# A change to a kernel

A Trainium2 kernel in Tile. Each change is traced through the code before it is run; then its result is given, and at the end why.

## The inputs

From the reference program:

~~~python
D_MODEL = 1024
BATCH = 1
SEQ = 256
DEPTH = 2
GRID_W = 64
CTX_LEN = 256
N_MIXERS = 2
N_RET_LAYERS = (DEPTH + 1) // 2
N_DIFF_LAYERS = DEPTH // 2
RET_HEADS = 4
RET_DK = D_MODEL // RET_HEADS
RET_DV = 2 * RET_DK
RET_CHUNK = 128
RET_IN = 2 * RET_HEADS * RET_DK + 3 * RET_HEADS * RET_DV
DIFF_HEADS = 8
DIFF_D = D_MODEL // (2 * DIFF_HEADS)
DIFF_Q_BLOCK = 128
FFN_HIDDEN = ((8 * D_MODEL // 3 + 127) // 128) * 128
CONV_W = 3
ROPE_BASE = 10000.0
EPS = 1e-6
DEPTH_2 = 1
HEAD_DIM = 64
N_HEADS_A = 8
N_HEADS_B = 8
D_A = N_HEADS_A * HEAD_DIM
D_B = N_HEADS_B * HEAD_DIM
N_IDX_HEADS = 8
IDX_DIM = 64
D_RNN = 512
N_RNN_BLOCKS = 8
RNN_BLOCK = D_RNN // N_RNN_BLOCKS
CONV_WIDTH = 4
LRU_C = 8.0
D_FF = 4 * D_MODEL
MOBA_BLOCK = 256
MOBA_TOPK = 3
DSA_MAX_TOPK = 256
Q_BLOCK = 128
N_BUCKETS = 32
MAX_DISTANCE = 128
N_BRANCHES = 3
N_ATTN_HEADS = N_HEADS_A + N_HEADS_B
NEG = -1e30
D_IN = sum(IN_SPLITS)
IN_OFFSETS = tuple(int(o) for o in np.cumsum(IN_SPLITS)[:-1])
def setup_inputs(seed=0):
    out = dict(first_inputs(seed))
    for name, value in second_inputs(seed + 1).items():
        if name != "x":
            out[name + "_2"] = value
    return out
def setup_inputs(seed=0):
    import zlib
    import numpy as np
    out = dict(_drawn_inputs(seed))
    spreads = {}
    factors = {'diff_lq1': 2.963,
     'diff_lk1': 4.29,
     'diff_lq2': 2.922,
     'diff_lk2': 3.953,
     'ffn_conv_b': 5.168,
     'b_r_2': 8.0,
     'b_i_2': 4.522}
    for name, (base, spread) in spreads.items():
        noise = np.random.default_rng([zlib.crc32(name.encode()), seed]).standard_normal(out[name].shape)
        drawn = base * np.exp(spread * noise) if base else spread * noise
        out[name] = __import__('jax').numpy.asarray(drawn.astype(out[name].dtype))
    for name, factor in factors.items():
        out[name] = (out[name] * factor).astype(out[name].dtype)
    return out
~~~

## The kernel

This version passes the check below. Parts that the changes do not touch are left out, as marked.

~~~python
# ... lines 1 to 5 stand in the diff
from concourse import mybir
from concourse._compat import with_exitstack
F32 = mybir.dt.float32
F32R = mybir.dt.float32r
F16 = mybir.dt.float16
AF = mybir.ActivationFunctionType
ALU = mybir.AluOpType
AX = mybir.AxisListType
P = 128
D = 1024
KC = 8
# ... lines 17 to 19 left out
LAM_INIT = 0.8 - 0.6 * math.exp(-0.3)
NEG = -1e30
CTX, X = 0, 1
DEBUG = {}
@with_exitstack
def block_kernel(ctx: ExitStack, tc: tile.TileContext, A, out):
    nc = tc.nc
    V, S, G, T = nc.vector, nc.scalar, nc.gpsimd, nc.tensor
    cst = ctx.enter_context(tc.tile_pool(name="cst", bufs=1))
    sp = ctx.enter_context(tc.tile_pool(name="sp", bufs=2))
    psp = ctx.enter_context(tc.tile_pool(name="psp", bufs=2, space=bass.MemoryType.PSUM))
    dp = ctx.enter_context(tc.tile_pool(name="dp", bufs=1, space=bass.MemoryType.DRAM))
# ... lines 32 to 35 left out
    def big(shape, dt=F32):
        return sp.tile(shape, dt, tag="big", bufs=14, name=nm("big"))
    def mid(shape, dt=F32):
        return sp.tile(shape, dt, tag="mid", bufs=4, name=nm("mid"))
    def sml(shape, dt=F32):
        n = 1
        for d in shape[1:]:
            n *= d
        if n <= 256:
            return sp.tile(shape, dt, tag="s1", bufs=5, name=nm("s1"))
        return sp.tile(shape, dt, tag="sml", bufs=4, name=nm("sml"))
    def tiny(shape, dt=F32):
        return sp.tile(shape, dt, tag="tiny", bufs=6, name=nm("tiny"))
    def junk():
        return sp.tile([P, 512], F32, tag="junk", bufs=1, name=nm("junk"))
    def bank():
        return psp.tile([P, 512], F32, tag="ps", bufs=2, name=nm("ps"))
    def nbank():
        return psp.tile([P, 512], F32, tag="nr", bufs=2, name=nm("nr"))
    def abank():
        return psp.tile([P, 512], F32, tag="at", bufs=4, name=nm("at"))
    def const(name, shape, dt=F32, make=None):
        t = cst.tile(shape, dt, name=name) if make is None else make(shape, dt)
        nc.sync.dma_start(t, A[name])
        return t
    def ph_a(shape, dt=F32):
        return sp.tile(shape, dt, tag="ph_a", bufs=1, name=nm("ph_a"))
    def ph_b(shape, dt=F32):
        return sp.tile(shape, dt, tag="ph_b", bufs=1, name=nm("ph_b"))
    def dump(key, ap):
        if key in DEBUG:
# ... lines 67 to 72 stand in the diff
        return st
    def split_w(st, half):
        hl = sp.tile([P, 2, 1024], F32R, tag="hl", bufs=5, name=nm("hl"))
        src = st[:, 1024 * half:1024 * half + 1024]
        S.activation(hl[:, 0, :], src, AF.Copy)
        V.tensor_tensor(hl[:, 1, :], src, f32(hl[:, 0, :]), op=ALU.subtract)
        return hl
    def wchunks(src):
        st = load_w(src)
        return [split_w(st, 0), split_w(st, 1)]
    def mm3(o, lh, ll, rh, rl, start, stop):
# ... lines 84 to 91 stand in the diff
        r = tiny([P, width])
        G.tensor_tensor(r, v, nhalf[:, 0:width], op=ALU.pow)
        return r
    def rms2(halves, n):
        ss = tiny([P, 2])
        for i in range(2):
            S.activation(junk()[:, 0:halves[i].shape[-1]], halves[i], AF.Square, scale=n ** -0.5,
                         accum_out=ss[:, i:i + 1])
# ... lines 100 to 126 stand in the diff
        gb = bg[:, 0, :]
        V.scalar_tensor_tensor(gb, pa, a_ind[:, g:g + 1], gb, op0=ALU.add, op1=ALU.add)
        V.tensor_tensor(gb, gb, bg[:, 1, :], op=ALU.mult)
        pt = nbank()
        for q in range(4):
            T.transpose(pt[:, 128 * q:128 * q + 128], gb[:, 128 * q:128 * q + 128], ident)
        vt = cst.tile([P, 2, 4, 4], F32, name=f"vec{l}{g}")
        V.tensor_copy(vt, pt.rearrange("p (q j r) -> p r j q", q=4, j=4, r=32)[:, 0:2])
        vec[l, g] = vt.rearrange("p s j q -> p s (j q)")
        if g > 0:
            j0 = 0 if g == 1 else 2
            for s in range(2):
                for j in range(2):
                    r = 32 * (j0 + j) + s
                    nc.sync.dma_start(grow[l, g - 1, s:s + 1, 512 * j:512 * j + 512], gb[r:r + 1, :])
    def ada_v(l, g):
        streams = (CTX, X) if l == 0 or g == 0 else (X,)
        pa = nbank()
        for half in range(2):
            acc = big([P, 2, 1024])
            for k in range(KC):
                t = mid([P, 1024])
                nc.sync.dma_start(t, A["ada_w"][(l * 3 + g) * 8 + k][:, 1024 * half:1024 * half + 1024])
                for s in streams:
                    if k == 0:
                        V.tensor_scalar(acc[:, s, :], t, cs[:, k, s:s + 1], None, op0=ALU.mult)
# ... lines 153 to 160 stand in the diff
                    T.matmul(pa[r:r + 32, :], sel[:, s, :], acc[:, s, 512 * j:512 * j + 512],
                             start=(i == 0), stop=(i == len(streams) - 1))
            if half == 0:
                yield
        ada_finish(l, g, pa)
        yield
    def gate_row(l, g, s):
        t = mid([P, D])
# ... lines 169 to 183 stand in the diff
            xn = sml([P, 4, 128])
            xf = xn.rearrange("p q t -> p (q t)")
            src = hs[:, tb, 512 * half:512 * half + 512]
            if half == 0:
                V.tensor_scalar(xf, src, r, None, op0=ALU.mult)
            else:
                S.activation(xf, src, AF.Copy, scale=r)
            pt = bank_of()
# ... lines 192 to 194 left out
    def scale_shift(o, i, k, scale_of, shift_of, on_act):
        if shift_of is None:
            if on_act:
                S.activation(o, i, AF.Copy, scale=scale_of(k))
            else:
                V.tensor_scalar(o, i, scale_of(k), None, op0=ALU.mult)
        elif on_act:
            S.activation(o, i, AF.Identity, bias=shift_of(k), scale=scale_of(k))
        else:
            V.tensor_scalar(o, i, scale_of(k), shift_of(k), op0=ALU.mult, op1=ALU.add)
    def norm_to_T(hs, scale_of, shift_of):
        uh = big([P, KC, 256], F32R)
        ul = big([P, KC, 256], F32R)
        def emit(tb, half, pt, u):
            for q in range(4):
                scale_shift(u[:, q, :], pt[:, 128 * q:128 * q + 128], 4 * half + q, scale_of, shift_of, q % 2 == 1)
            oh = uh[:, 4 * half:4 * half + 4, 128 * tb:128 * tb + 128]
            ol = ul[:, 4 * half:4 * half + 4, 128 * tb:128 * tb + 128]
            S.activation(oh, u, AF.Copy)
            V.tensor_tensor(ol, u, f32(oh), op=ALU.subtract)
        return lambda tb: norm_tb(hs, tb, emit), (uh, ul)
    def mod_T(l, which, s):
        if which == 0:
            v = vec[l, 0]
            return norm_to_T(h[s], lambda k: v[:, s, 8 + k:9 + k], lambda k: v[:, s, k:k + 1])
        v1, v2 = vec[l, 1], vec[l, 2]
        return norm_to_T(h[s], lambda k: v2[:, s, k:k + 1], lambda k: v1[:, s, 8 + k:9 + k])
# ... lines 222 to 229 left out
    SKEW = 4
    def rows_out(*args):
        for _ in rows_gen(*args):
            pass
    def rows_gen(srcs, nk, lhs, done, skew=0):
# ... lines 235 to 241 left out
        for src in srcs:
# ... lines 243 to 251 left out
        done(0, acc[0])
        for k, hl in late:
            step(k, 1, hl)
            yield
        done(1, acc[1])
    def rows_mm3(o, xh, xl, wh, wl, start, stop):
# ... lines 258 to 263 stand in the diff
        for j in range(NPAIR):
            if j % 4 == 0:
                hid.append(big([P, min(4, NPAIR - j), 2, 256], F32R))
# ... lines 267 to 272 stand in the diff
                    cch = (c0, c1)[k // 4]
                    o = 256 * (k % 4) + 128 * part
                    mm3(pv[:, 256 * part:256 * part + 256], cch[:, 0, o:o + 128], cch[:, 1, o:o + 128],
                        uh[:, k, :], ul[:, k, :], k == 0, k == KC - 1)
            t = sml([P, 256])
            V.tensor_scalar(t, pv[:, 256:512], cw[:, 1:2], cw[:, 3:4], op0=ALU.mult, op1=ALU.add)
# ... lines 279 to 282 left out
            S.activation(hd[:, 0, :], t, AF.Copy)
            V.tensor_tensor(hd[:, 1, :], t, f32(hd[:, 0, :]), op=ALU.subtract)
        g_t = gate_row(l, 2, s)
        def done(tb, banks):
            residual(h[s], tb, banks, g_t)
            nxt(tb)
# ... lines 289 to 341 stand in the diff
        S.dma_start(fcw[l], A["ffn_conv"][l])
    e_tab = const("e_tab", [P, 2, 512], F16, ph_b)
# ... lines 344 to 357 stand in the diff
        for _ in range(n):
            while more_ada:
                try:
                    next(more_ada[0])
                    break
                except StopIteration:
                    more_ada.pop(0)
    PSEG = {0: {0: [(0, 0, 0, 512)], 1: [(512, 128, 0, 384)], 2: [(896, 256, 0, 256)], 3: [(1152, 384, 0, 128)]},
            1: {0: [(0, 0, 384, 128), (128, 256, 128, 256)], 1: [(384, 0, 256, 256), (640, 256, 0, 256)],
                2: [(896, 256, 384, 128)], 3: [(1024, 256, 256, 256)]}}
    def pcol(d, jb, qb):
        for (c, p0, m0, w) in PSEG[d][jb]:
# ... lines 370 to 397 stand in the diff
            dump("q0", qk[:, 0])
        gtab = mid([P, 2, 512])
        for d in range(2):
            S.activation(gtab[:, d, :], e_tab[:, d, :], AF.Exp, scale=lg[:, 4 * d + hd:4 * d + hd + 1])
            o = 384 * d
            V.tensor_tensor(gtab[:, d, o:o + 128], gtab[:, d, o:o + 128], tri[:, d, :], op=ALU.mult)
# ... lines 404 to 411 stand in the diff
                pb = bank()
                for k in range(KC):
                    o = 512 * (k % 2)
# ... lines 415 to 426 stand in the diff
                return pp[d][:, part, c:c + w]
            o = 384 * d + c - 896
            return pp[2][:, part, o:o + w]
        for jb in range(4):
            pb = abank()
# ... lines 432 to 435 left out
            for d in range(2):
                for (c, p0, m0, w) in PSEG[d][jb]:
                    t = sml([P, 512])
                    V.scalar_tensor_tensor(t[:, 0:w], pb[:, p0:p0 + w], 1.0 / 16.0,
                                           gtab[:, d, m0:m0 + w], op0=ALU.mult, op1=ALU.mult)
# ... lines 441 to 451 stand in the diff
            for d in range(2):
                js = [(jb, pcol(d, jb, qb)) for jb in range(4) if pcol(d, jb, qb) is not None]
                for i, (jb, c) in enumerate(js):
                    rows_mm3(ob[d], pslice(d, c, 128, 0), pslice(d, c, 128, 1), vh[:, jb, :], vl[:, jb, :],
                             i == 0, i == len(js) - 1)
                S.activation(junk(), ob[d], AF.Square, scale=512 ** -0.5, accum_out=ss[:, d:d + 1])
            v = tiny([P, 2])
            V.tensor_scalar(v, ss, EPS, None, op0=ALU.add)
            r = power(v, 2)
            for d in range(2):
                V.scalar_tensor_tensor(sg[d][:, qb, :], ob[d], r[:, d:d + 1], sg[d][:, qb, :],
                                       op0=ALU.mult, op1=ALU.mult)
            G.tensor_tensor(sg[0][:, qb, :], sg[0][:, qb, :], sg[1][:, qb, :], op=ALU.add)
# ... lines 465 to 471 stand in the diff
        pt = nbank()
        for q in range(4):
            T.transpose(pt[:, 128 * q:128 * q + 128], src[:, 128 * q:128 * q + 128], ident)
        ptv = pt.rearrange("p (q t) -> p q t", q=4)
        k0 = 4 * (hd % 2)
# ... lines 477 to 479 left out
        V.tensor_tensor(ol, ptv, f32(oh), op=ALU.subtract)
    for s in (CTX, X):
        yT_r[s] = ([big([P, 8, 256], F32R) for _ in range(2)], [big([P, 8, 256], F32R) for _ in range(2)])
        for tb in range(2):
            yt = big([P, NH - 1, 512])
            nc.sync.dma_start(yt, yscr[2 * s + tb].rearrange("h p f -> p h f"))
            for hd in range(NH - 1):
                y_feat(s, tb, hd, yt[:, hd, :])
# ... lines 488 to 494 stand in the diff
        h[s] = big([P, 2, D])
        nc.sync.dma_start(h[s], A["ctx" if s == CTX else "x"])
        def done(tb, banks):
            residual(h[s], tb, banks, g_t)
# ... lines 499 to 527 stand in the diff
        uh, ul = u
        for tb in range(2):
            cs_ = slice(128 * tb, 128 * tb + 128)
            pb = bank()
            for k in range(KC):
# ... lines 533 to 538 stand in the diff
        pt = nbank()
        for q in range(4):
            T.transpose(pt[:, 128 * q:128 * q + 128], t[:, 128 * q:128 * q + 128], ident)
        S.activation(dst[:, :, pos:pos + 128], pt.rearrange("p (q t) -> p q t", q=4), AF.Copy)
    def evac_k_ctx(g):
# ... lines 544 to 550 stand in the diff
            t = sml([P, 8, 64])
            V.tensor_tensor(t, pb.rearrange("p (s e) -> p s e", s=8),
                            dcos[:, tb:tb + 1, :].to_broadcast([P, 8, 64]), op=ALU.mult)
            t2 = sml([P, 8, 2, 2, 16])
            pv = pb.rearrange("p (s a b e) -> p s a b e", s=8, a=2, b=2)
            sn = dsin[:, tb, :].rearrange("p (a b e) -> p a b e", a=2, b=2)
            for a in range(2):
                for b in range(2):
                    V.tensor_tensor(t2[:, :, a, b, :], pv[:, :, a, 1 - b, :],
                                    sn[:, a:a + 1, b, :].to_broadcast([P, 8, 16]), op=ALU.mult)
# ... lines 561 to 589 stand in the diff
        e, pT = [un[:, 0, :], un[:, 1, :]], un[:, 2, :]
        y, y2 = un[:, 3, 0:128], un[:, 3, 128:256]
# ... lines 592 to 594 left out
        for sb in range(2):
# ... lines 596 to 604 left out
        V.tensor_scalar(e[1], e[1], r2, None, op0=ALU.mult)
        V.scalar_tensor_tensor(e[0], e[0], rz[:, 0:1], e[1], op0=ALU.mult, op1=ALU.add)
        yield
        pt = nbank()
# ... lines 609 to 617 left out
        V.tensor_scalar(v, ss, EPS, None, op0=ALU.add)
# ... lines 619 to 627 left out
    def pipeline(units):
        live = []
        units = list(units)
        while units or live:
            if units:
                live.append(units.pop(0))
            for u in list(live):
                try:
                    next(u)
                except StopIteration:
                    live.remove(u)
            yield
    def weave(*gens):
        gens = [list(g) for g in gens]
        while gens:
            for g in list(gens):
                for _ in range(g[1]):
                    try:
                        next(g[0])
                    except StopIteration:
                        gens.remove(g)
                        break
    def run(gen):
        for _ in gen:
            pass
# ... lines 653 to 673 stand in the diff
    uh, ul = uT
    bias = [big([P, 8, 256]) for _ in range(2)]
    a = bscr[:, :, :]
    for i in range(2):
        nc.sync.dma_start(bias[i], bass.AP(tensor=a.tensor, offset=a.offset + 127 + i * 8 * P * 383,
                                           ap=[[382, P], [P * 383, 8], [1, 256]]))
    def projT(i, evac):
        c0, c1 = wchunks(A["mix_in"][i])
        pb = bank()
        for m in range(2):
            for k in range(KC):
                cch = (c0, c1)[k // 4]
# ... lines 686 to 693 left out
    def projR512(i, dst):
        ch = wchunks(A["mix_in"][i]) + wchunks(A["mix_in"][i + 1])
        for tb in range(2):
# ... lines 697 to 709 left out
    pb = bank()
    for k in range(KC):
        cch, o = kw[k // 4], 256 * (k % 4)
        mm3(pb[:, 0:256], cch[:, 0, o:o + 128], cch[:, 1, o:o + 128], uh[:, k, :], ul[:, k, :], k == 0, k == KC - 1)
    S.activation(kiT, pb[:, 0:256], AF.Copy)
    pb = bank()
    for k in range(KC):
        cch, o = kw[k // 4], 256 * (k % 4) + 128
        mm3(pb[:, 0:256], cch[:, 0, o:o + 128], cch[:, 1, o:o + 128], uh[:, k, :], ul[:, k, :], k == 0, k == KC - 1)
    wiT = sml([P, 256])
    V.tensor_copy(wiT, pb[:, 0:256])
    for tb in range(2):
        pt = bank()
        T.transpose(pt[:, 0:128], wiT[:, 128 * tb:128 * tb + 128], ident)
# ... lines 724 to 730 stand in the diff
    scores = [sml([P, 128 * (qb + 1)]) for qb in range(2)]
    def index_scores():
        for qb in range(2):
            nk = 128 * (qb + 1)
            sc = scores[qb]
            for h2 in range(2):
                for e in range(2):
# ... lines 738 to 744 left out
                    for i in range(2):
                        hd = 4 * h2 + 2 * i + e
# ... lines 747 to 760 left out
        for qb in range(2):
# ... lines 762 to 770 left out
    def attn_unit(br, h2, e, qb):
# ... lines 772 to 779 left out
        pb = abank()
# ... lines 781 to 790 left out
        V.tensor_reduce(mx, lt, axis=AX.X, op=ALU.max)
# ... lines 792 to 798 left out
        pt = nbank()
# ... lines 800 to 809 left out
        for i in range(2):
            c0 = 64 * (4 * h2 + 2 * i + e)
# ... lines 812 to 815 left out
        if e == 1 and qb == 1:
            pov = po.rearrange("p (i t) -> p i t", i=2)
            yh_ = yT[br][:, 0, 2 * h2:2 * h2 + 2, :]
            S.activation(yh_, pov, AF.Copy)
            V.tensor_tensor(yT[br][:, 1, 2 * h2:2 * h2 + 2, :], pov, f32(yh_), op=ALU.subtract)
        yield
    def attention(br):
        yT[br] = big([P, 2, 4, 256], F32R)
# ... lines 824 to 835 stand in the diff
        at, ygl = pr[2][:, 0], pr[2][:, 1]
        yield from projT512(15, xp)
        for b in range(4):
            V.tensor_scalar(xcv[:, b, :], xp[:, b, :], lruc[:, b, 3:4], lruc[:, b, 4:5], op0=ALU.mult, op1=ALU.add)
# ... lines 840 to 844 left out
        for w, dst in ((0, rt), (1, it_)):
# ... lines 846 to 854 left out
        S.activation(flat(rt), flat(rt), AF.Tanh, scale=0.5)
        S.activation(flat(rt), flat(rt), AF.Sqrt, scale=-1.0)
        S.activation(flat(ygl), flat(ygl), AF.Gelu_apprx_tanh)
        yield
        V.scalar_tensor_tensor(flat(rt), flat(at), 1.0, flat(rt), op0=ALU.add, op1=ALU.mult)
        V.scalar_tensor_tensor(flat(it_), flat(it_), 1.0, flat(xcv), op0=ALU.add, op1=ALU.mult)
        V.scalar_tensor_tensor(flat(rt), flat(rt), 0.5, flat(it_), op0=ALU.mult, op1=ALU.mult)
        for b in range(4):
            V.tensor_tensor_scan(xcv[:, b, :], at[:, b, :], rt[:, b, :], 0.0, op0=ALU.mult, op1=ALU.add)
        G.tensor_tensor(flat(xcv), flat(xcv), flat(ygl), op=ALU.mult)
# ... lines 865 to 907 left out
    nf, (uh, ul) = norm_to_T(h[X], lambda k: g2[:, 1, k:k + 1], None)
# ... lines 909 to 929 left out
        c0, c1 = wchunks(A["mlp_up"][i])
        pb = bank()
# ... lines 932 to 955 left out
    res = []
# ... lines 957 to 963 left out
def _pvec(v):
    return v.reshape(-1, P).T
def layout(inp):
    I = {k: np.asarray(v) for k, v in inp.items()}
    f = np.float32
    L = {}
# ... lines 970 to 979 left out
    for l in range(2):
        plan = [[(None, 0), (ng[l, 0], 1)], [(ng[l, 1], 0), (None, 0)], [(ng[l, 2], 1), (ng[l, 3], 0)]]
        for g in range(3):
            for v in range(2):
                gv, one = plan[g][v]
                for j in range(2):
                    for s in range(2):
                        row = 32 * (2 * v + j) + s
                        o = 2048 * g + 1024 * v + 512 * j
                        bg[l * 3 + g, row, 0] = I["ada_b"][l][o:o + 512]
# ... lines 990 to 996 stand in the diff
    perm = np.concatenate([dA, dA + 64])
    for hd in range(NH):
        tiles += _tiles(w, [hd * 256 + perm, 1024 + hd * 256 + perm], 8)
        for o in (2048, 4096, 6144):
            tiles += _tiles(w, [np.arange(o + hd * 512, o + hd * 512 + 512)], 4)
    L["ret_in"] = np.stack(tiles)
    L["ret_out"] = np.stack(_tiles(I["ret_w_out"][0], [np.arange(1024)], 2))
# ... lines 1004 to 1010 left out
    L["e_tab"] = np.stack([np.maximum(m - j, 0), np.maximum(j + 384 - m, 0)], 1).astype(np.float16)
    i = np.arange(P)[None]
    L["tri"] = np.stack([(i >= j), (i <= j)], 1).astype(np.float16)
    sp = np.zeros((P, 12), f)
# ... lines 1015 to 1021 stand in the diff
        up += _tiles(wu, [np.concatenate([np.arange(128 * q, 128 * q + 128), 2816 + np.arange(128 * q, 128 * q + 128)])
                          for q in range(NPAIR)], 8)
        dn += _tiles(I["ffn_w_down"][l], [np.arange(1024)], 2)
        cv.append(np.stack([_pvec(I["ffn_conv_w"][l][t]) for t in range(3)] + [_pvec(I["ffn_conv_b"][l])], 2))
    L["ffn_up"], L["ffn_down"], L["ffn_conv"] = np.stack(up), np.stack(dn), np.stack(cv)
    L["diff_in"] = np.stack(_tiles(I["diff_w_in"][0], _cols(0, 512, 6), 4))
    L["diff_out"] = np.stack(_tiles(I["diff_w_out"][0], [np.arange(1024)], 2))
# ... lines 1029 to 1043 left out
    nf = np.maximum(n, 1).astype(f)
# ... lines 1045 to 1065 left out
    ch = [[_tiles(I[q][0], [c], 4)[0] for q in ("w_pa_2", "w_pb_2", "w_pc_2")] for c in _cols(0, 256, 4)]
    ch = sum(ch, [])
# ... lines 1068 to 1083 left out
    gw = np.zeros((P, 2, 4, P), f)
# ... lines 1085 to 1103 left out
~~~

## The check

Each version is built for the chip and then run in the instruction-level simulator with its race detector on. The run must end, and the outputs must be finite and agree with the reference within bounds. A version can fail by a data race, a semaphore race, a deadlock, NaN or inf, wrong values, a read of memory that it has not written, or a refusal by the build. The simulator fills memory that was never written with NaN and refuses most reads of bytes that still belong to an earlier tile. Tile gives a tile its slot at its first write; tiles of one tag take their slots in the order in which the code first writes them, while other ready work may be reordered; a deadlock over slots is found when the kernel is built.

## Change 1, to the kernel above

~~~diff
--- before.py
+++ after.py
@@ -1,5 +1,5 @@
 import math
-from contextlib import ExitStack
+from contextlib import ExitStack, contextmanager
 import numpy as np
 import concourse.bass as bass
 import concourse.tile as tile
@@ -67,6 +67,18 @@
             nc.sync.dma_start(DEBUG[key], ap)
     def f32(ap):
         return ap.bitcast(F32)
+    @contextmanager
+    def in_order():
+        traced = nc.cur_bb.bb.instructions
+        last = traced[-1] if len(traced) else None
+        yield
+        start = 0 if last is None else next(k for k in reversed(range(len(traced))) if traced[k] is last) + 1
+        prev = {i.engine: i.name for i in traced[:start]}
+        for i in traced[start:]:
+            if i.engine in prev:
+                tc.add_manual_dep(i, prev[i.engine], mybir.DependencyInfo(
+                    mybir.DependencyClass.NoSync, mybir.DependencyReason.DATA), reason="in_order")
+            prev[i.engine] = i.name
     def load_w(src):
         st = sp.tile([P, 2048], F32, tag="st", bufs=2, name=nm("st"))
         nc.sync.dma_start(st, src)
@@ -84,8 +96,8 @@
         T.matmul(o, lh, rh, start=start, stop=False)
         T.matmul(o, lh, rl, start=False, stop=False)
         T.matmul(o, ll, rh, start=False, stop=stop)
+    cc = const("cc", [P, 54])
     ident = const("ident", [P, P])
-    cc = const("cc", [P, 16])
     nhalf = cst.tile([P, 16], F32, name="nhalf")
     V.memset(nhalf, -0.5)
     def power(v, width=1):
@@ -100,27 +112,17 @@
         v = tiny([P, 1])
         V.tensor_scalar(v, ss[:, 0:1], ss[:, 1:2], EPS, op0=ALU.add, op1=ALU.add)
         return power(v)
-    cs = cst.tile([P, 8, 32], F32, name="cs")
-    V.memset(cs, 0.0)
-    S.activation(cs[:, :, 0], cc[:, 0:8], AF.Silu)
-    S.activation(cs[:, :, 1], cc[:, 8:16], AF.Silu)
+    cs = cst.tile([P, 8, 2], F32, name="cs")
+    S.activation(cs.rearrange("p k s -> p s k"), cc[:, 0:16].rearrange("p (s k) -> p s k", s=2), AF.Silu)
+    cs32 = sml([P, 8, 32])
+    V.memset(cs32, 0.0)
+    V.tensor_copy(cs32[:, :, 0:2], cs)
     sel = cst.tile([P, 2, 32], F32, name="sel")
     V.memset(sel, 0.0)
     for i in range(2):
         V.memset(sel[:, i, i:i + 1], 1.0)
     vec = {}
     grow = dp.tile([2, 2, 2, D], F32, name="grow")
-    def ada_steps(l, g, load=load_w):
-        pa = nbank()
-        for k in range(KC):
-            st = load(A["ada_w"][(l * 3 + g) * 8 + k])
-            for j in range(4):
-                T.matmul(pa[32 * j:32 * j + 32, :], cs[:, k, :], st[:, 512 * j:512 * j + 512],
-                         start=(k == 0), stop=(k == KC - 1))
-            if k < KC - 1:
-                yield
-        ada_finish(l, g, pa)
-        yield
     def ada_finish(l, g, pa):
         bg = mid([P, 2, 512])
         nc.sync.dma_start(bg, A["ada_bg"][l * 3 + g])
@@ -153,8 +155,7 @@
                     else:
                         V.scalar_tensor_tensor(acc[:, s, :], t, cs[:, k, s:s + 1], acc[:, s, :],
                                                op0=ALU.mult, op1=ALU.add)
-                if k < KC - 1:
-                    yield
+                yield
             for i, s in enumerate(streams):
                 for j in range(2):
                     r = 32 * (2 * half + j)
@@ -169,15 +170,59 @@
         a = grow[l, g - 1, s, :]
         nc.sync.dma_start(t, bass.AP(tensor=a.tensor, offset=a.offset, ap=[[0, P], [1, D]]))
         return t
-    h = [big([P, 2, D]), big([P, 2, D])]
-    S.dma_start(h[CTX], A["ctx"])
-    S.dma_start(h[X], A["x"])
-    def load_big(src):
-        st = big([P, 2048])
-        nc.sync.dma_start(st, src)
-        return st
-    a_ind = const("ada_ind", [P, 3])
-    first_ada = [load_big(A["ada_w"][k]) for k in range(KC)]
+    lgt = cc[:, 42:54]
+    def softplus_neg(n_cols):
+        z = cst.tile([P, n_cols], F32, name="sp_z")
+        e = cst.tile([P, n_cols], F32, name="sp_e")
+        d = cst.tile([P, n_cols], F32, name="sp_d")
+        q = cst.tile([P, n_cols], F32, name="sp_q")
+        V.tensor_scalar(z, lgt, -1.0, None, op0=ALU.mult)
+        V.tensor_tensor(d, lgt, z, op=ALU.max)
+        S.activation(e, d, AF.Exp, scale=-1.0)
+        V.tensor_scalar(d, e, 2.0, None, op0=ALU.add)
+        V.reciprocal(d, d)
+        V.tensor_tensor(e, e, d, op=ALU.mult)
+        V.tensor_tensor(d, e, e, op=ALU.mult)
+        V.tensor_scalar(q, d, 1.0 / 17.0, 1.0 / 15.0, op0=ALU.mult, op1=ALU.add)
+        for c in (13.0, 11.0, 9.0, 7.0, 5.0, 3.0, 1.0):
+            V.tensor_tensor(q, q, d, op=ALU.mult)
+            V.tensor_scalar(q, q, 1.0 / c, None, op0=ALU.add)
+        V.tensor_tensor(q, q, e, op=ALU.mult)
+        V.tensor_scalar(z, z, 0.0, None, op0=ALU.max)
+        V.scalar_tensor_tensor(q, q, 2.0, z, op0=ALU.mult, op1=ALU.add)
+        return q
+    spl = softplus_neg(12)
+    lg = cst.tile([P, 8], F32, name="lg")
+    V.tensor_scalar(lg, spl[:, 0:8], -1.0, None, op0=ALU.mult)
+    def load_first(half):
+        res = []
+        for i in range(4):
+            st = big([P, 2, 1024])
+            nc.sync.dma_start(st, A["ada_w"][2 * i:2 * i + 2][:, :, 1024 * half:1024 * half + 1024]
+                              .rearrange("k p f -> p k f"))
+            res.append(st)
+        return res
+    def ada_first_mm(pa, ws, i0, i1):
+        for k in range(2 * i0, 2 * i1):
+            for j in range(4):
+                T.matmul(pa[32 * j:32 * j + 32, 0:256], cs32[:, k, :], ws[k // 2][:, k % 2, 256 * j:256 * j + 256],
+                         start=(k == 0), stop=(k == KC - 1))
+    def ada_first(half, pa):
+        sb = sml([P, 256])
+        V.tensor_copy(sb, pa[:, 0:256])
+        pt = nbank()
+        for q in range(2):
+            T.transpose(pt[:, 128 * q:128 * q + 128], sb[:, 128 * q:128 * q + 128], ident)
+        vt = cst.tile([P, 2, 8], F32, name=f"first{half}")
+        b = cc[:, 16 + 8 * half:24 + 8 * half]
+        V.tensor_tensor(vt.rearrange("p s (j q) -> p s j q", j=4),
+                        pt[:, 0:256].rearrange("p (q j r) -> p r j q", q=2, j=4)[:, 0:2],
+                        b.rearrange("p (j q) -> p j q", j=4).unsqueeze(1).to_broadcast([P, 2, 4, 2]), op=ALU.add)
+        if half == 1:
+            V.scalar_tensor_tensor(vt, vt, 1.0, cc[:, 32:40].unsqueeze(1).to_broadcast([P, 2, 8]),
+                                   op0=ALU.add, op1=ALU.mult)
+        return vt
+    h = [None, None]
     def norm_tb(hs, tb, emit, bank_of=nbank):
         r = rms2([hs[:, tb, 0:512], hs[:, tb, 512:1024]], D)
         for half in range(2):
@@ -258,6 +303,13 @@
         T.matmul(o, xh, wh, start=start, stop=False)
         T.matmul(o, xh, wl, start=False, stop=False)
         T.matmul(o, xl, wh, start=False, stop=stop)
+    pending = []
+    def flush(n=100):
+        while pending and n:
+            pending.pop(0)()
+            n -= 1
+    def later(f):
+        return lambda tb: pending.append(lambda: f(tb))
     def ffn(l, s, uT, nxt, skew):
         uh, ul = uT
         hid = []
@@ -267,6 +319,8 @@
             hd = hid[-1][:, j % 4]
             cw = fcw[l][:, j, :]
             c0, c1 = wchunks(A["ffn_up"][l * NPAIR + j])
+            if j in (3, 5):
+                flush(1)
             pv = nbank() if j % 3 == 2 and j > 4 else bank()
             for part in (1, 0):
                 for k in range(KC):
@@ -289,53 +343,117 @@
         rows_out([A["ffn_down"][l * 11 + i] for i in range(11)], NPAIR,
                  lambda k, tb: (hid[k // 4][:, k % 4, 0, 128 * tb:128 * tb + 128],
                                 hid[k // 4][:, k % 4, 1, 128 * tb:128 * tb + 128]), done, skew)
-    raw = [None, None]
-    for s in (CTX, X):
-        raw[s] = big([P, KC, 256])
-        def emit(tb, half, pt, u, s=s):
+    raw = [big([P, KC, 256]), big([P, KC, 256])]
+    def raw_norm(s, tbs=(0, 1)):
+        def emit(tb, half, pt, u):
             o = raw[s][:, 4 * half:4 * half + 4, 128 * tb:128 * tb + 128]
             V.tensor_copy(o, pt.rearrange("p (q t) -> p q t", q=4))
-        for tb in range(2):
+        for tb in tbs:
             norm_tb(h[s], tb, emit, abank)
-    for _ in ada_steps(0, 0, lambda src: first_ada.pop(0)):
-        pass
-    lgt = cst.tile([P, 12], F32, name="lgt")
-    S.dma_start(lgt, A["softplus_in"])
-    def softplus_neg(n_cols):
-        z = cst.tile([P, n_cols], F32, name="sp_z")
-        e = cst.tile([P, n_cols], F32, name="sp_e")
-        d = cst.tile([P, n_cols], F32, name="sp_d")
-        q = cst.tile([P, n_cols], F32, name="sp_q")
-        V.tensor_scalar(z, lgt, -1.0, None, op0=ALU.mult)
-        V.tensor_tensor(d, lgt, z, op=ALU.max)
-        S.activation(e, d, AF.Exp, scale=-1.0)
-        V.tensor_scalar(d, e, 2.0, None, op0=ALU.add)
-        V.reciprocal(d, d)
-        V.tensor_tensor(e, e, d, op=ALU.mult)
-        V.tensor_tensor(d, e, e, op=ALU.mult)
-        V.tensor_scalar(q, d, 1.0 / 17.0, 1.0 / 15.0, op0=ALU.mult, op1=ALU.add)
-        for c in (13.0, 11.0, 9.0, 7.0, 5.0, 3.0, 1.0):
-            V.tensor_tensor(q, q, d, op=ALU.mult)
-            V.tensor_scalar(q, q, 1.0 / c, None, op0=ALU.add)
-        V.tensor_tensor(q, q, e, op=ALU.mult)
-        V.tensor_scalar(z, z, 0.0, None, op0=ALU.max)
-        V.scalar_tensor_tensor(q, q, 2.0, z, op0=ALU.mult, op1=ALU.add)
-        return q
-    spl = softplus_neg(12)
-    lg = cst.tile([P, 8], F32, name="lg")
-    V.tensor_scalar(lg, spl[:, 0:8], -1.0, None, op0=ALU.mult)
-    U = [None, None]
-    for s in (CTX, X):
-        uh, ul = big([P, KC, 256], F32R), big([P, KC, 256], F32R)
-        v = vec[0, 0]
+    def mod_first(s, shift, u):
+        uh, ul = u
+        def split(k, t):
+            S.activation(uh[:, k:k + 2], t, AF.Copy)
+            V.tensor_tensor(ul[:, k:k + 2], t, f32(uh[:, k:k + 2]), op=ALU.subtract)
+        last = None
+        for k in range(0, KC, 2):
+            t = sml([P, 2, 256])
+            for i in range(2):
+                scale_shift(t[:, i, :], raw[s][:, k + i, :], k + i, lambda k: v_scale[:, s, k:k + 1],
+                            (lambda k: v_shift[:, s, k:k + 1]) if shift else None, i == 1)
+            if last:
+                split(*last)
+                yield
+            last = (k, t)
+        split(*last)
+        yield
+    def pair():
+        return big([P, KC, 256], F32R), big([P, KC, 256], F32R)
+    def qk_mm(pb, ch, s, u):
+        uh, ul = u
+        for m in range(2):
+            for k in range(KC):
+                cch = ch[k // 4]
+                o = 256 * (k % 4) + 128 * m
+                mm3(pb[m][:, 256 * s:256 * s + 256], cch[:, 0, o:o + 128], cch[:, 1, o:o + 128],
+                    uh[:, k, :], ul[:, k, :], k == 0, k == KC - 1)
+    def shift_bias(ch):
+        pa = nbank()
         for k in range(KC):
-            scale_shift(raw[s][:, k, :], raw[s][:, k, :], k, lambda k: v[:, s, 8 + k:9 + k],
-                        lambda k: v[:, s, k:k + 1], k % 2 == 1)
-            if k % 2 == 1:
-                ks = slice(k - 1, k + 1)
-                S.activation(uh[:, ks], raw[s][:, ks], AF.Copy)
-                V.tensor_tensor(ul[:, ks], raw[s][:, ks], f32(uh[:, ks]), op=ALU.subtract)
-        U[s] = (uh, ul)
+            j, o = k % 4, 256 * (k % 4)
+            for part in range(2):
+                T.matmul(pa[32 * j:32 * j + 32, 0:256], sh32[:, k, :], f32(ch[k // 4][:, part, o:o + 256]),
+                         start=(k < 4 and part == 0), stop=(k >= 4 and part == 1))
+        sb = sml([P, 256])
+        S.activation(sb, pa[:, 0:256], AF.Copy)
+        pt = nbank()
+        for m in range(2):
+            T.matmul(pt[:, 2 * m:2 * m + 2], sb[:, 128 * m:128 * m + 128], cc[:, 40:42], start=True, stop=True)
+        b = tiny([P, 4])
+        V.tensor_copy(b, pt[:, 0:4])
+        return b
+    def qk_k(pb, ch, s, u, ks):
+        uh, ul = u
+        for k in ks:
+            for m in range(2):
+                cch = ch[k // 4]
+                o = 256 * (k % 4) + 128 * m
+                mm3(pb[m][:, 256 * s:256 * s + 256], cch[:, 0, o:o + 128], cch[:, 1, o:o + 128],
+                    uh[:, k, :], ul[:, k, :], k == 0, k == KC - 1)
+    UA, U = [None, None], [None, None]
+    opening = in_order()
+    opening.__enter__()
+    h = [big([P, 2, D]), big([P, 2, D])]
+    nc.sync.dma_start(h[CTX], A["ctx"])
+    w_scale = load_first(1)
+    st_qk = [load_w(A["ret_in"][0])]
+    nc.sync.dma_start(h[X], A["x"])
+    st_qk.append(load_w(A["ret_in"][1]))
+    w_shift = load_first(0)
+    pa = nbank()
+    ada_first_mm(pa, w_scale, 0, 2)
+    raw_norm(CTX, (0,))
+    ada_first_mm(pa, w_scale, 2, 3)
+    raw_norm(CTX, (1,))
+    ada_first_mm(pa, w_scale, 3, 4)
+    v_scale = ada_first(1, pa)
+    pb_q, pb_k = [abank(), abank()], [abank(), abank()]
+    UA[CTX] = pair()
+    ch_q = []
+    for i, _ in enumerate(mod_first(CTX, False, UA[CTX])):
+        if i % 2 == 0:
+            ch_q.append(split_w(st_qk[0], i // 2))
+        qk_k(pb_q, ch_q, CTX, UA[CTX], (2 * i, 2 * i + 1))
+    ch_k = [split_w(st_qk[1], 0)]
+    raw_norm(X, (0,))
+    ch_k.append(split_w(st_qk[1], 1))
+    raw_norm(X, (1,))
+    qk_k(pb_k, ch_k, CTX, UA[CTX], range(KC))
+    pa = nbank()
+    ada_first_mm(pa, w_shift, 0, 4)
+    UA[X] = pair()
+    for i, _ in enumerate(mod_first(X, False, UA[X])):
+        qk_k(pb_q, ch_q, X, UA[X], (2 * i, 2 * i + 1))
+    v_shift = ada_first(0, pa)
+    sh32 = sml([P, 8, 32])
+    G.memset(sh32, 0.0)
+    V.tensor_copy(sh32[:, :, 0:2], v_shift.rearrange("p s k -> p k s"))
+    qk_k(pb_k, ch_k, X, UA[X], range(KC))
+    st_v = [load_w(A["ret_in"][2 + i]) for i in range(2)]
+    ch_v = []
+    U[CTX] = pair()
+    for i, _ in enumerate(mod_first(CTX, True, U[CTX])):
+        if i == 1:
+            ch_v.append(split_w(st_v[0], 0))
+    first_qk = [(pb_q, shift_bias(ch_q))]
+    ch_v.append(split_w(st_v[0], 1))
+    ch_v.append(split_w(st_v[1], 0))
+    first_qk.append((pb_k, shift_bias(ch_k)))
+    U[X] = pair()
+    for i, _ in enumerate(mod_first(X, True, U[X])):
+        if i == 0:
+            ch_v.append(split_w(st_v[1], 1))
+    a_ind = const("ada_ind", [P, 3])
     dump("u_ctx", f32(U[CTX][0]))
     fcw = [cst.tile([P, NPAIR, 4], F32, name=f"fcw{l}") for l in range(2)]
     for l in range(2):
@@ -344,14 +462,6 @@
     tri = const("tri", [P, 2, 128], F16)
     rtab = const("rtab", [P, 2, 256], F32, ph_a)
     rcos, rsin = rtab[:, 0, :], rtab[:, 1, :]
-    relb = const("relb", [33, 16])
-    onehot = const("onehot", [33, 384], F32, sml)
-    pb = nbank()
-    T.matmul(pb[0:16, 0:384], relb, onehot, start=True, stop=True)
-    btab = sml([16, 384])
-    V.tensor_copy(btab, pb[0:16, 0:384])
-    bscr = dp.tile([16, P, 383], F32, name="bscr")
-    nc.sync.dma_start(bscr, btab[:, 0:383].unsqueeze(1).to_broadcast([16, P, 383]))
     yscr = dp.tile([4, NH - 1, P, 512], F32, name="yscr")
     more_ada = [ada_v(l, g) for (l, g) in ((0, 1), (0, 2), (1, 0), (1, 1), (1, 2))]
     def ada_some(n):
@@ -370,28 +480,32 @@
             if p0 <= 128 * qb < p0 + w:
                 return c + 128 * qb - p0
         return None
+    ada_late = 1
+    ada_rate = (1, 1, 2, 2)
     for hd in range(NH):
         base = hd * 8
         qk = big([P, 2, 2, 512])
         for which in range(2):
-            c0, c1 = wchunks(A["ret_in"][base + which])
-            pb = [bank(), bank()]
-            for m in range(2):
+            if hd == 0:
+                pb, b = first_qk[which]
+            else:
+                ch, b = wchunks(A["ret_in"][base + which]), None
+                pb = [bank(), bank()]
                 for s in range(2):
-                    uh, ul = U[s]
-                    for k in range(KC):
-                        cch = (c0, c1)[k // 4]
-                        o = 256 * (k % 4) + 128 * m
-                        mm3(pb[m][:, 256 * s:256 * s + 256], cch[:, 0, o:o + 128], cch[:, 1, o:o + 128],
-                            uh[:, k, :], ul[:, k, :], k == 0, k == KC - 1)
+                    qk_mm(pb, ch, s, U[s])
             dst = qk[:, which]
             for m in range(2):
-                S.activation(dst[:, m, 0:256], pb[m][:, 0:256], AF.Copy)
+                if b is None:
+                    S.activation(dst[:, m, 0:256], pb[m][:, 0:256], AF.Copy)
+                else:
+                    S.activation(dst[:, m, 0:256], pb[m][:, 0:256], AF.Identity, bias=b[:, 2 * m:2 * m + 1])
             t = [sml([P, 256]) for _ in range(4)]
-            V.tensor_tensor(t[0], pb[0][:, 256:512], rcos, op=ALU.mult)
-            V.tensor_tensor(t[1], pb[1][:, 256:512], rsin, op=ALU.mult)
-            V.tensor_tensor(t[2], pb[0][:, 256:512], rsin, op=ALU.mult)
-            V.tensor_tensor(t[3], pb[1][:, 256:512], rcos, op=ALU.mult)
+            for i, (m, tab) in enumerate(((0, rcos), (1, rsin), (0, rsin), (1, rcos))):
+                if b is None:
+                    V.tensor_tensor(t[i], pb[m][:, 256:512], tab, op=ALU.mult)
+                else:
+                    V.scalar_tensor_tensor(t[i], pb[m][:, 256:512], b[:, 2 * m + 1:2 * m + 2], tab,
+                                           op0=ALU.add, op1=ALU.mult)
             G.tensor_tensor(dst[:, 0, 256:512], t[0], t[1], op=ALU.subtract)
             G.tensor_tensor(dst[:, 1, 256:512], t[2], t[3], op=ALU.add)
         if hd == 0:
@@ -404,8 +518,8 @@
         vh = big([P, 4, 512], F32R)
         vl = big([P, 4, 512], F32R)
         sg = [big([P, 4, 512]), big([P, 4, 512])]
-        def rows512(i0, evac):
-            ch = wchunks(A["ret_in"][base + i0]) + wchunks(A["ret_in"][base + i0 + 1])
+        def rows512(i0, evac, ch=None):
+            ch = ch or wchunks(A["ret_in"][base + i0]) + wchunks(A["ret_in"][base + i0 + 1])
             for tb4 in range(4):
                 uh, ul = U[tb4 // 2]
                 cs_ = slice(128 * (tb4 % 2), 128 * (tb4 % 2) + 128)
@@ -415,12 +529,13 @@
                     rows_mm3(pb, uh[:, k, cs_], ul[:, k, cs_], ch[k // 2][:, 0, o:o + 512],
                              ch[k // 2][:, 1, o:o + 512], k == 0, k == KC - 1)
                 evac(tb4, pb)
+                ada_some(ada_rate[hd])
         def evac_v(tb4, pb):
             S.activation(vh[:, tb4, :], pb, AF.Copy)
             V.tensor_tensor(vl[:, tb4, :], pb, f32(vh[:, tb4, :]), op=ALU.subtract)
-        ada_some(4)
-        rows512(2, evac_v)
-        ada_some(4)
+        rows512(2, evac_v, ch_v if hd == 0 else None)
+        if hd == 0:
+            opening.__exit__(None, None, None)
         pp = [big([P, 2, 896], F32R), big([P, 2, 896], F32R), big([P, 2, 768], F32R)]
         def pslice(d, c, w, part):
             if c < 896:
@@ -441,11 +556,8 @@
                     hi, lo = pslice(d, c, w, 0), pslice(d, c, w, 1)
                     S.activation(hi, t[:, 0:w], AF.Copy)
                     G.tensor_tensor(lo, t[:, 0:w], f32(hi), op=ALU.subtract)
-        ada_some(4)
         rows512(4, lambda tb4, pb: S.activation(sg[0][:, tb4, :], pb, AF.Silu))
-        ada_some(4)
         rows512(6, lambda tb4, pb: S.activation(sg[1][:, tb4, :], pb, AF.Silu))
-        ada_some(4)
         def retain(qb):
             ss = tiny([P, 2])
             ob = [abank(), abank()]
@@ -465,7 +577,17 @@
         if hd < NH - 1:
             for qb in range(4):
                 retain(qb)
+                ada_some(ada_rate[hd])
                 nc.sync.dma_start(yscr[qb, hd], sg[0][:, qb, :])
+    with in_order():
+        relb = const("relb", [33, 16])
+        onehot = const("onehot", [33, 384], F32, sml)
+        pb = nbank()
+        T.matmul(pb[0:16, 0:384], relb, onehot, start=True, stop=True)
+        btab = sml([16, 384])
+        V.tensor_copy(btab, pb[0:16, 0:384])
+        bscr = dp.tile([16, P, 383], F32, name="bscr")
+        nc.sync.dma_start(bscr, btab[:, 0:383].unsqueeze(1).to_broadcast([16, P, 383]))
     yT_r = {}
     def y_feat(s, tb, hd, src):
         yh, yl = yT_r[s]
@@ -488,7 +610,8 @@
         for tb in range(2):
             retain(2 * s + tb)
             y_feat(s, tb, NH - 1, sg[0][:, 2 * s + tb, :])
-    ada_some(100)
+    while len(more_ada) > 3:
+        ada_some(1)
     def ret_out(s, nxt, skew):
         yh, yl = yT_r[s]
         g_t = gate_row(0, 1, s)
@@ -499,29 +622,33 @@
             nxt[0](tb)
         def mk():
             f, u = mod_T(0, 1, s)
-            nxt[0] = f
+            nxt[0] = f if s == CTX else later(f)
             nxt[1] = u
         mk()
-        rows_out([A["ret_out"][i] for i in range(8)], 16,
+        gen = rows_gen([A["ret_out"][i] for i in range(8)], 16,
                  lambda k, tb: (yh[k // 8][:, k % 8, 128 * tb:128 * tb + 128],
                                 yl[k // 8][:, k % 8, 128 * tb:128 * tb + 128]), done, skew)
+        for _ in gen:
+            ada_some(ada_late)
         return nxt[1]
     uc = ret_out(CTX, [None, None], 0)
     dump("h_ret_ctx", h[CTX])
     ux = ret_out(X, [None, None], 0)
+    ada_some(100)
     dump("h_ret_x", h[X])
     f, uc1 = mod_T(1, 0, CTX)
-    ffn(0, CTX, uc, f, 0)
+    ffn(0, CTX, uc, later(f), 0)
     dump("h_ffn_ctx", h[CTX])
     uc = uc1
     f, ux1 = mod_T(1, 0, X)
-    ffn(0, X, ux, f, SKEW)
+    ffn(0, X, ux, later(f), SKEW)
     ux = ux1
     dump("h_ffn_x", h[X])
     kT = [big([P, 4, 512]) for _ in range(2)]
     vv = [big([P, 4, 512]) for _ in range(2)]
     qT = big([P, 8, 256])
-    dtab = const("dtab", [P, 2, 2, 64], F32, ph_a)
+    with in_order():
+        dtab = const("dtab", [P, 2, 2, 64], F32, ph_a)
     dcos, dsin = dtab[:, 0], dtab[:, 1]
     def proj512(i0, u, evac):
         ch = wchunks(A["diff_in"][i0]) + wchunks(A["diff_in"][i0 + 1])
@@ -533,6 +660,7 @@
                 o = 512 * (k % 2)
                 rows_mm3(pb, uh[:, k, cs_], ul[:, k, cs_], ch[k // 2][:, 0, o:o + 512],
                          ch[k // 2][:, 1, o:o + 512], k == 0, k == KC - 1)
+            flush(1)
             evac(tb, pb)
             yield
     def heads_T(t, dst, pos):
@@ -544,7 +672,7 @@
         def f(tb, pb):
             t = sml([P, 512])
             S.activation(t, pb, AF.Copy)
-            heads_T(t, kT[g], 256 + 128 * tb)
+            pending.append(lambda: heads_T(t, kT[g], 256 + 128 * tb))
         return f
     def evac_rope(dst, heads):
         def f(tb, pb):
@@ -561,29 +689,33 @@
             t3 = sml([P, 512])
             G.tensor_tensor(t3, t.rearrange("p s e -> p (s e)"),
                             t2.rearrange("p s a b e -> p (s a b e)"), op=ALU.add)
-            heads_T(t3, dst[:, heads], 128 * tb)
+            pending.append(lambda: heads_T(t3, dst[:, heads], 128 * tb))
         return f
-    def ctx_kv(g):
-        yield from proj512(4 + 2 * g, uc, evac_k_ctx(g))
-        yield from proj512(8 + 2 * g, uc, lambda tb, pb: S.activation(vv[g][:, 2 + tb, :], pb, AF.Copy))
-    lq = const("lq", [P, 4, 64], F32, sml)
-    lpr = sml([P, 2, 64])
-    V.tensor_tensor(lpr[:, 0, :], lq[:, 0, :], lq[:, 1, :], op=ALU.mult)
-    V.tensor_tensor(lpr[:, 1, :], lq[:, 2, :], lq[:, 3, :], op=ALU.mult)
-    lsum = cst.tile([P, 2], F32, name="lsum")
-    V.tensor_reduce(lsum, lpr, axis=AX.X, op=ALU.add)
-    lexp = cst.tile([P, 2], F32, name="lexp")
-    S.activation(lexp, lsum, AF.Exp)
-    nlam = cst.tile([P, 1], F32, name="nlam")
-    V.tensor_tensor(nlam, lexp[:, 1:2], lexp[:, 0:1], op=ALU.subtract)
-    V.tensor_scalar(nlam, nlam, -LAM_INIT, None, op0=ALU.add)
-    subg = const("subg", [P, 128], F32, ph_b)
+    def ctx_k(g):
+        return proj512(4 + 2 * g, uc, evac_k_ctx(g))
+    def ctx_v(g):
+        return proj512(8 + 2 * g, uc, lambda tb, pb: S.activation(vv[g][:, 2 + tb, :], pb, AF.Copy))
+    with in_order():
+        lq = const("lq", [P, 4, 64], F32, sml)
+        lpr = sml([P, 2, 64])
+        V.tensor_tensor(lpr[:, 0, :], lq[:, 0, :], lq[:, 1, :], op=ALU.mult)
+        V.tensor_tensor(lpr[:, 1, :], lq[:, 2, :], lq[:, 3, :], op=ALU.mult)
+        lsum = cst.tile([P, 2], F32, name="lsum")
+        V.tensor_reduce(lsum, lpr, axis=AX.X, op=ALU.add)
+        lexp = cst.tile([P, 2], F32, name="lexp")
+        S.activation(lexp, lsum, AF.Exp)
+        nlam = cst.tile([P, 1], F32, name="nlam")
+        V.tensor_tensor(nlam, lexp[:, 1:2], lexp[:, 0:1], op=ALU.subtract)
+        V.tensor_scalar(nlam, nlam, -LAM_INIT, None, op0=ALU.add)
+        subg = const("subg", [P, 128], F32, ph_b)
     yTh = big([P, 8, 256], F32R)
     yTl = big([P, 8, 256], F32R)
-    def x_qkv(g):
-        yield from proj512(4 + 2 * g, ux, evac_rope(kT[g], slice(0, 4)))
-        yield from proj512(8 + 2 * g, ux, lambda tb, pb: S.activation(vv[g][:, tb, :], pb, AF.Copy))
-        yield from proj512(0 + 2 * g, ux, evac_rope(qT, slice(4 * g, 4 * g + 4)))
+    def x_k(g):
+        return proj512(4 + 2 * g, ux, evac_rope(kT[g], slice(0, 4)))
+    def x_v(g):
+        return proj512(8 + 2 * g, ux, lambda tb, pb: S.activation(vv[g][:, tb, :], pb, AF.Copy))
+    def x_q(g):
+        return proj512(0 + 2 * g, ux, evac_rope(qT, slice(4 * g, 4 * g + 4)))
     def diff_unit(g, hq, qb, s_bank, o_bank):
         hd = 4 * g + hq
         un = big([P, 4, 512])
@@ -653,21 +785,28 @@
     def chain(*gens):
         for g in gens:
             yield from g
-    run(ctx_kv(0))
-    run(x_qkv(0))
-    weave((pipeline(diff_unit(0, hq, qb, abank, abank) for qb in range(2) for hq in range(4)), 1),
-          (chain(ctx_kv(1), x_qkv(1)), 1))
+    run(ctx_k(0))
+    run(ctx_v(0))
+    flush()
+    run(chain(x_k(0), x_q(0), x_v(0)))
+    flush()
     g_t = gate_row(1, 1, X)
     nf, ux = mod_T(1, 1, X)
     def done(tb, banks):
         residual(h[X], tb, banks, g_t)
         nf(tb)
-    weave((pipeline(diff_unit(1, hq, qb, bank, nbank) for qb in range(2) for hq in range(4)), 1),
-          (rows_gen([A["diff_out"][i] for i in range(4)], 8,
-                    lambda k, tb: (yTh[:, k, 128 * tb:128 * tb + 128], yTl[:, k, 128 * tb:128 * tb + 128]),
-                    done, SKEW), 1))
+    units = pipeline(diff_unit(g, hq, qb, *((bank, nbank) if g else (abank, abank)))
+                     for g in range(2) for qb in range(2) for hq in range(4))
+    fill = chain(ctx_k(1), x_k(1), x_q(1), ctx_v(1), x_v(1),
+                 rows_gen([A["diff_out"][i] for i in range(4)], 8,
+                          lambda k, tb: (yTh[:, k, 128 * tb:128 * tb + 128], yTl[:, k, 128 * tb:128 * tb + 128]),
+                          done, SKEW))
+    for _ in units:
+        next(fill)
+    run(fill)
     dump("h_diff", h[X])
-    g2 = const("g2", [P, 2, 8])
+    with in_order():
+        g2 = const("g2", [P, 2, 8])
     nf2, uT = norm_to_T(h[X], lambda k: g2[:, 0, k:k + 1], None)
     ffn(1, X, ux, nf2, SKEW)
     dump("h_fb", h[X])
@@ -724,7 +863,8 @@
         V.tensor_copy(wi[:, tb, :], pt[:, 0:8])
     qiT = mid([P, 4, 256])
     run(projT512(1, qiT))
-    cmask = const("cmask", [P, 256], F32, ph_a)
+    with in_order():
+        cmask = const("cmask", [P, 256], F32, ph_a)
     idx_scale = (8 ** -0.5) * (64 ** -0.5)
     pen_t = ph_b([P, 384])
     pen = [pen_t[:, 0:128], pen_t[:, 128:384]]
@@ -824,12 +964,13 @@
         yield from pipeline(attn_unit(br, h2, e, qb) for h2 in range(2) for e in range(2) for qb in range(2))
     flat = lambda t: t.rearrange("p a t -> p (a t)")
     def recurrence():
-        lruc = const("lruc", [P, 4, 8])
-        gw = const("gw", [P, 2, 4, 128], F32, mid)
-        hb = cst.tile([P, 2, 4], F32, name="hb")
-        V.tensor_scalar(hb, lruc[:, :, 5:7].rearrange("p b c -> p c b"), 0.5, None, op0=ALU.mult)
-        nsp = cst.tile([P, 4], F32, name="nsp")
-        V.tensor_scalar(nsp, spl[:, 8:12], -4.0, None, op0=ALU.mult)
+        with in_order():
+            lruc = const("lruc", [P, 4, 8])
+            gw = const("gw", [P, 2, 4, 128], F32, mid)
+            hb = cst.tile([P, 2, 4], F32, name="hb")
+            V.tensor_scalar(hb, lruc[:, :, 5:7].rearrange("p b c -> p c b"), 0.5, None, op0=ALU.mult)
+            nsp = cst.tile([P, 4], F32, name="nsp")
+            V.tensor_scalar(nsp, spl[:, 8:12], -4.0, None, op0=ALU.mult)
         pr = [big([P, 2, 4, 256]) for _ in range(3)]
         xp, xcv = pr[0][:, 0], pr[0][:, 1]
         rt, it_ = pr[1][:, 0], pr[1][:, 1]
@@ -990,7 +1131,12 @@
                         ind[row, g] = one
                         bg[l * 3 + g, row, 1] = 1.0 if gv is None else gv[512 * j:512 * j + 512]
     L["ada_bg"], L["ada_ind"] = bg, ind
-    L["cc"] = np.concatenate([L["cc"][:, 8:16], L["cc"][:, 0:8]], 1)
+    pick = np.zeros((P, 2), f)
+    for r in range(P):
+        if r % 32 < 2:
+            pick[r, r % 32] = 1.0
+    L["cc"] = np.concatenate([L["cc"][:, 8:16], L["cc"][:, 0:8], _pvec(I["ada_b"][0][0:1024]),
+                              _pvec(I["ada_b"][0][1024:2048]), _pvec(I["norm_g"][0, 0]), pick], 1)
     w = I["ret_w_in"][0]
     tiles = []
     dA = np.concatenate([np.arange(0, 64), np.arange(128, 192)])
@@ -1015,7 +1161,7 @@
     sp[:, 0:4] = I["ret_decay_f"][0][None]
     sp[:, 4:8] = I["ret_decay_b"][0][None]
     sp[:, 8:12] = _pvec(I["lru_lambda_2"][0])
-    L["softplus_in"] = sp
+    L["cc"] = np.concatenate([L["cc"], sp], 1)
     up, cv, dn = [], [], []
     for l in range(2):
         wu = I["ffn_w_up"][l]
~~~

### Trace

1. The diff, in order.
 - `in_order`: NoSync edges along each engine's traced order.
 - `cc` grows from 16 to 54 columns; `cs` shrinks to [P,8,2]; `cs32` (tag s1) is added; `ada_steps` goes.
 - `ada_v` yields on every k.
 - `softplus_neg` moves up and reads `cc[:, 42:54]`; `load_first`, `ada_first_mm` and `ada_first` are new (tags big, nr, s1).
 - `pending`, `flush` and `later` defer closures; `ffn` flushes at j = 3 and 5.
 - The opening is rewritten: raw, UA, U, `pb_q`/`pb_k` (tag at), `shift_bias`, `ch_v` (tag hl).
 - Head loop: bias on q/k, `ada_rate`; the `relb`/`bscr` block moves after the loop.
 - `ret_out` runs ada steps; norms become `later`.
 - The diff stage splits into `ctx_k`, `ctx_v`, `x_k`, `x_v`, `x_q`; `weave` gives way to `units` and `fill`.
 - Several consts go inside `in_order`; the `layout` of `cc` changes.

2. `cc` layout: 16 + 8 + 8 + 8 + 2 + 12 = 54. Bias halves are read at 16:24 and 24:32, the norm gain at 32:40, pick at 40:42, softplus input at 42:54. All match the two concatenations.

3. Does `ada_first` map columns right? Half 1 loads columns 1024..2047; quadrant j holds 256j..256j+255. After the transposes, `pt[p, 128q+32j+s]` is column 256j+128q+p, hence k = 2j+q, which is the `(j q)` order of `vt`. The bias is added, then `(vt + 1) * gain` for half 1. The matmuls have M = 32, one quadrant each, start at k = 0: the Trainium skill's PSUM page makes `first_mm` clear per bank and quadrant, so interleaved quadrants do not disturb each other.

4. `shift_bias`: quadrant j = k%4 takes k = j and k = j+4, two parts each, four matmuls, start at (k<4, part 0), stop at (k>=4, part 1). The pick matmul sums rows 32j+s over j; rows 2..31 come from zeros of `sh32`. Column 2m+s of `b` is then read as 2m (CTX) and 2m+1 (X). The algebra holds: the unshifted product plus shift times W.

5. Do CTX and X in one bank of `pb_q` break accumulation? CTX finishes k = 7 at `for i, _ in enumerate(mod_first(CTX, False, ...))` before X's start at k = 0. X's start clears bits, not data, and CTX accumulates no more there. `mod_first` yields four times; at trip i, chunks 2i and 2i+1 are split. `ch_q[1]` is appended at i = 2, before k = 4.

6. Slots in the opening. Big, by first write: h 1, w_scale 4, h[X] 1, w_shift 4, raw[CTX] 1, UA[CTX] 2, raw[X] 1 = 14 of 14 without any release; UA[X] takes slots of w_scale, whose readers precede it. Tag hl: `ch_q` 2, `ch_k` 2, `ch_v[0]` = 5 of 5; `ch_v[1]` and `[2]` follow `shift_bias(ch_q)`, the last reader of `ch_q`; `ch_v[3]` follows `shift_bias(ch_k)`. Tag at: `pb_q` 2, raw_norm(X) on the other 2, then `pb_k` 2. No cycle.

7. Edge direction in `in_order`: `tc.add_manual_dep(i, prev[...])` goes from the later instruction to the earlier, so nothing waits on what follows it.

8. Ada steps: each generator yields 8+1+8+1 = 18 times, 90 in all. `while len(more_ada) > 3` leaves (0,1) and (0,2) exhausted before `gate_row(0, 1, s)`; `ada_some(100)` covers the rest before `mod_T(1, 0, CTX)`.

9. Deferred norms: `ret_out(X)` queues two; `ffn(0, CTX)` flushes at j = 3 and 5, before `ffn(0, X, ux, ...)`. That one flushes CTX's two, so `uc` is written before `ctx_k(0)`. X's two pop in `ctx_k(0)` and its two transposes in `ctx_v(0)`, ahead of `x_k(0)`. Each queue is drained in time.

10. Now the diff stage: which `ux` does `x_k(1)` take? The helper is `def x_k(g): return proj512(4 + 2 * g, ux, evac_rope(...))`, so it looks up `ux` when it is called. `x_k(0)`, `x_q(0)` and `x_v(0)` are called in `run(chain(x_k(0), x_q(0), x_v(0)))`, while `ux` is the layer-1 attention input, `ux1`. Next comes `nf, ux = mod_T(1, 1, X)`, which rebinds the same function-level name to a fresh pair from `norm_to_T` (`uh = big(...)`, `ul = big(...)`). Only afterwards is `fill = chain(ctx_k(1), x_k(1), x_q(1), ctx_v(1), x_v(1), rows_gen(...))` evaluated. Calling these now passes the new pair. In the removed code, `x_qkv(1)` stood in the first `weave`, ahead of this rebinding.

11. Who writes that new pair? Only `nf(tb)`, from `done`, which `rows_gen` calls at its end, as the last member of `fill`. First trips: fill steps 0 and 1 are `ctx_k(1)` on `uc`, sound. Step 2 is `x_k(1)` with tb = 0: `uh, ul = u`, then `rows_mm3(pb, uh[:, k, cs_], ul[:, k, cs_], ...)` reads the pair at k = 0, before any write of it in the trace. Steps 3, 4, 5, 8 and 9 do likewise. Does a flush fill it? The `nf` of this pair is not wrapped in `later`, and `flush()` ran empty before. Nothing closes it.

12. Consequence: the tile has no first write before this read, hence no contents of its own. The matmul reads bytes never written, or still an earlier tile's, which the check refuses. Had it been let through, kT[1], qT heads 4..7 and vv[1] would come from the wrong activations.

13. Remaining places, briefly. Pending transposes for g = 1 pop one step later, so k and q precede unit 8 at trip 8. Whether vv[1] and the length of `fill` suit the stages of `diff_unit` depends on left-out yields; no verdict rests on that. The bscr move keeps its write ahead of the later bias loads.

14. Weighing: the opening arithmetic, banks and slots hold. The rebinding of `ux` before the `fill` calls is certain on every schedule and comes ahead of any numeric comparison. Expected is a refused read of an unwritten tile; a build refusal of the same read is the lesser alternative.

Verdict before the run: it reads memory that it has not written, or goes out of bounds (chance of passing: 4 in 100).

### Result

The version read memory that it had not written, or went out of bounds.

~~~text
RuntimeError: Attempt to read data for sbuf tensor big_1199_9107 (id: 982) accessed memory that's potentially conflicting with
  - big_922_6707 (line 37, id: 752)
~~~

## Trying a fix

Steps 10 and 11 found it. `big_1199_9107` is a `big` tile read before its own first write, and its bytes still belong to `big_922_6707`, made at line 37. That fits `x_k(1)` reading the rebound `ux`. A separate name restores the input for all three group-1 calls.

~~~diff
--- before.py
+++ after.py
@@ -792,5 +792,5 @@
     flush()
     g_t = gate_row(1, 1, X)
-    nf, ux = mod_T(1, 1, X)
+    nf, ux2 = mod_T(1, 1, X)
     def done(tb, banks):
         residual(h[X], tb, banks, g_t)
@@ -809,5 +809,5 @@
         g2 = const("g2", [P, 2, 8])
     nf2, uT = norm_to_T(h[X], lambda k: g2[:, 0, k:k + 1], None)
-    ffn(1, X, ux, nf2, SKEW)
+    ffn(1, X, ux2, nf2, SKEW)
     dump("h_fb", h[X])
     uh, ul = uT
~~~

`x_k(1)`, `x_q(1)` and `x_v(1)` now get the pair flushed before them, and `ffn` gets the pair that `nf` writes. The old pair lives until `x_v(1)`, beside `uc`, `kT`, `vv`, `qT`, `yTh`, `yTl` and `h[X]`: 12 of 14 `big` slots, leaving 2 for units. The main risk is a unit reading `vv[1]` before fill steps 8 and 9, since its stages are left out. A pass is likely. Chance of passing: 77 in 100.

The patched version passed the check.

The run confirms the rename: the refused read is gone, and the left-out stages of `diff_unit` did not break the check (the patched version was not run on a chip). The patch cures the fault; it adds no ordering and gives up no part of the change. Both lines are needed, since `ffn(1, X, ux, ...)` would otherwise read the layer-1 attention input. The forecast's worry about `vv[1]` concerned stages left out, so it could not be counted there.

## Why change 1 failed

The rule that decides the case is the check's: it refuses most reads of bytes that still belong to an earlier tile, this one among them.

In the kernel before the change, the rebinding of `ux` stood after the `weave` that had consumed `x_qkv(1)`, so every projection of `x_qkv(1)` had read the old pair by then.

A chip would be harmed by the code alone: the X halves of kT[1] and vv[1], and half of qT, would come from foreign bytes (not run).

The trace in hindsight. Steps 10 and 11 decided it, and they hold. Recounted: `cc` has 54 columns, 14 big slots fill, 18 yields per generator make 90, and `fill` steps 2, 3, 4, 5, 8 and 9 read the new pair. Step 12 says too much in its last sentence: only the X halves of kT[1] and vv[1] read the new pair, since `ctx_k(1)` and `ctx_v(1)` fill the other halves from `uc`. The message settles the doubts of steps 12 and 14: a refused read over bytes of an earlier tile, and no build refusal. Step 13 left the stages of `diff_unit` open because lines are left out; the patched version, which keeps that interleaving, settles it for the check.

To carry over. When calls that capture a variable are moved past a statement that rebinds it, evaluate the name at the moment of each call. Then find the writer of the newly bound tiles and check that it runs before the first read.
